# A change to a kernel

A Trainium2 kernel in raw Bass. Each change is traced through the code before it is run; then its result is given, and at the end why.

## The inputs

From the reference program:

~~~python
D_MODEL = 1024
BATCH = 1
SEQ = 1024
DEPTH = 2
DEC_BATCH = 8
DEC_SEQ = 4
PAST_LEN = 2048
PAGE_SIZE = 128
N_EVEN = (DEPTH + 1) // 2
N_ODD = DEPTH // 2
H_A = 4
DK_A = D_MODEL // 16
DV_A = D_MODEL // 8
CHUNK_RET = 128
H_B = 4
DH_B = D_MODEL // 16
DV_B = 2 * DH_B
Q_BLOCK = 128
H_C = 4
DK_C = D_MODEL // 8
DV_C = D_MODEL // 4
GATE_RANK = 16
GATE_TAU = 16.0
CHUNK_GLA = 64
D_FF = ((8 * D_MODEL // 3 + 127) // 128) * 128
CONV_W = 3
ROPE_THETA = 10000.0
EPS = 1e-6
AB_WIDTHS = (H_A * DK_A, H_A * DK_A, H_A * DV_A, H_A * DV_A, H_B * 2 * DH_B, H_B * 2 * DH_B, H_B * DV_B)
MIX_AB = H_A * DV_A + H_B * DV_B
C_WIDTHS = (H_C * DK_C, H_C * DK_C, H_C * DV_C, H_C * DV_C, GATE_RANK)
MIX_C = H_C * DV_C
kernel_name = 'hybrid_retention_diffattn_gla_convffn_step'
~~~

The reference program's inputs, by name, type and shape:

~~~text
x_prompt: float32 [1, 1024, 1024]
x_sample: float32 [8, 4, 1024]
cache_k: float32 [1, 160, 128, 4, 128]
cache_v: float32 [1, 160, 128, 4, 128]
state_ret: float32 [1, 8, 4, 64, 128]
state_gla: float32 [1, 8, 4, 128, 256]
state_conv: float32 [2, 8, 2, 5632]
page_table: int32 [8, 16]
c_prompt: float32 [1, 1024]
c_sample: float32 [8, 1024]
w_ada: float32 [2, 1024, 6144]
b_ada: float32 [2, 6144]
g_pre_mix: float32 [2, 1024]
g_post_mix: float32 [2, 1024]
g_pre_ffn: float32 [2, 1024]
g_post_ffn: float32 [2, 1024]
w_in_ab: float32 [1, 1024, 3072]
w_out_ab: float32 [1, 1024, 1024]
lam_q1: float32 [1, 64]
lam_k1: float32 [1, 64]
lam_q2: float32 [1, 64]
lam_k2: float32 [1, 64]
g_diff: float32 [1, 128]
w_in_c: float32 [1, 1024, 3088]
w_gate_c: float32 [1, 16, 512]
b_gate_c: float32 [1, 512]
g_gla: float32 [1, 256]
w_out_c: float32 [1, 1024, 1024]
w_up: float32 [2, 1024, 5632]
conv_w: float32 [2, 3, 5632]
conv_b: float32 [2, 5632]
w_down: float32 [2, 2816, 1024]
~~~

## The kernel

This version passes the check below. Parts that the changes do not touch are left out, as marked.

~~~python
from contextlib import ExitStack
import numpy as np
import concourse.bass as bass
from concourse import mybir
F32 = mybir.dt.float32
F32R = mybir.dt.float32r
I32 = mybir.dt.int32
ALU = mybir.AluOpType
ACT = mybir.ActivationFunctionType
AX = mybir.AxisListType
LN_EXP = "natural_log_exp_and_others"
P = 128
D = 1024
KB = D // P
SEQ = 1024
NB = 8
NS = 4
TS = NB * NS
T = SEQ + TS
# ... lines 20 to 22 left out
CH = 128
NCH = SEQ // CH
TILES = NCH + 1
H = 4
# ... lines 27 to 41 left out
    at, n = {}, 0
# ... lines 43 to 46 left out
        at[name] = (n, n + w)
# ... lines 48 to 57 left out
class Kit:
    def __init__(self, nc, stack, tag, spare=None):
        self.nc, self.stack, self.tag, self.spare, self.used = nc, stack, tag, spare, 0
    def sb(self, name, shape, dt=F32):
        n = int(np.prod(shape[1:]))
        if self.spare is not None and dt != F32R and self.used + n <= self.spare.shape[1]:
            view = self.spare[0:shape[0], self.used:self.used + n]
            self.used += n
            if dt != F32:
                view = view.bitcast(dt)
            names = "abcd"[:len(shape) - 1]
            return view.rearrange(f"p ({' '.join(names)}) -> p {' '.join(names)}",
                                  **dict(zip(names[1:], shape[2:]))) if len(shape) > 2 else view
        return self.stack.enter_context(self.nc.sbuf_tensor(f"{self.tag}_{name}", shape, dt))
# ... lines 72 to 74 left out
    def sem(self, name):
        Kit.taken.append(self.nc.alloc_semaphore(f"{self.tag}_{name}"))
        return Kit.taken[-1]
# ... lines 78 to 84 left out
        self.eng, self.sem, self.n, self.base = eng, sem, 0, 0
# ... lines 86 to 106 left out
        block = stack.enter_context(nc.Block())
        @block.sync
        def _(sp):
            sp.dma_start(g.const[:], consts).then_inc(landed, 16)
            sp.dma_start(g.vec[:], vecs).then_inc(landed, 16)
            for i, v in enumerate(g.lam_in):
                sp.dma_start(lam_rows[:, i, :], v.to_broadcast([P, 64])).then_inc(landed, 16)
        @block.vector
        def _(dve):
            nc.vector.memset(g.ones[:], 1.0)
            nc.vector.memset(g.eps[:], EPS)
            dve.wait_ge(landed, 96)
            chain = Seq(dve, ch)
            for i in range(2):
                chain.link(nc.vector.tensor_tensor(prod[:, i, :], lam_rows[:, 2 * i, :], lam_rows[:, 2 * i + 1, :],
                                                   ALU.mult))
            chain.link(nc.vector.tensor_reduce(out=dots[:], in_=prod[:], axis=AX.X, op=ALU.add))
            gd = g.vcol("g_diff")
            chain.link(nc.vector.tensor_scalar(gd, gd, 1.0 - LAM_INIT, None, ALU.mult))
            dve.wait_ge(ex, 1)
            chain.link(nc.vector.tensor_tensor(g.lam[:, 0:1], exps[:, 0:1], exps[:, 1:2], ALU.subtract))
            chain.link(nc.vector.tensor_scalar(g.lam[:, 1:2], g.lam[:, 0:1], LAM_INIT, -1.0, ALU.add, ALU.mult))
        @block.scalar
        def _(act):
            act.wait_ge(ch, 3)
            nc.scalar.activation(exps[:], dots[:], ACT.Exp).then_inc(ex, 1)
# ... lines 133 to 190 left out
def stage_modulation(nc, g, w_ada, cT_dram, n_units):
    with ExitStack() as stack:
        k = Kit(nc, stack, "ada")
        cT = k.sb("cT", [P, KB, C9])
        c_in, zeroed, silu, dv = k.sem("c_in"), k.sem("zeroed"), k.sem("silu"), k.sem("dv")
        ada = Modulation(nc, g, k, w_ada, 0)
        block = stack.enter_context(nc.Block())
        @block.sync
        def _(sp):
            sp.dma_start(cT[:], cT_dram).then_inc(c_in, 16)
            for n in range(n_units):
                if n >= 2:
                    sp.wait_ge(ada.multiplied, n - 1)
                ada.load(sp, n, n % 2)
        @block.scalar
        def _(act):
            ada.start_scalar(act)
            act.wait_ge(c_in, 16)
            act.wait_ge(zeroed, 1)
            nc.scalar.activation(g.silu_c[:, :, 0:C9], cT[:], ACT.Silu).then_inc(silu, 1)
            for n in range(n_units):
                ada.take(act, n)
        @block.tensor
        def _(pe):
            ada.start_tensor(pe)
            pe.wait_ge(silu, 1)
            for n in range(n_units + 1):
                if n < n_units:
                    ada.multiply(pe, n, n % 2, 16 * (n // 2 + 1))
                if n:
                    ada.turn(pe, n - 1)
        @block.vector
        def _(dve):
            nc.vector.memset(g.silu_c[:], 0.0).then_inc(zeroed, 1)
            ada.start_vector(dve)
            for n in range(n_units):
                ada.add(dve, n)
            dve.wait_ge(ada.added, n_units + 1)
            ada.finish(Seq(dve, dv), 0, range(n_units * BA // KB))
# ... lines 230 to 247 left out
        block = stack.enter_context(nc.Block())
# ... lines 249 to 258 left out
        at = {}
# ... lines 260 to 309 left out
        def _(sp):
            for n in range(NP):
                sp.dma_start(x[n][:], x_in[:, :, n * W:(n + 1) * W]).then_inc(x_landed[n], 16)
            if y is not None:
                for n in range(NP):
                    sp.wait_ge(dv, at[("x", n)])
                    sp.dma_start(x_out[:, :, n * W:(n + 1) * W], x[n][:]).then_inc(x_stored, 16)
                sp.wait_ge(x_stored, 16 * NP)
# ... lines 318 to 357 left out
        def _(pe):
            for j in range(len(jobs)):
                pe.wait_ge(squared, j + 1)
                if j >= NSL:
                    pe.wait_ge(logged, j - NSL + 1)
                for b in range(KB):
                    last = nc.tensor.matmul(ss[j % NSL][:, 0:W], g.ones[:], sq[j % NSL][:, b, :],
                                            start=(b == 0), stop=(b == KB - 1))
                last.then_inc(summed, 1)
        if pre is not None:
            @block.gpsimd
            def _(pool):
                for n in range(NP):
                    pool.wait_ge(scaled, n + 1)
                    nc.gpsimd.tensor_tensor(piece(g.ahi, n), hf[n % NSL][:], bc(g.ones[:, 0:1, None], [P, KB, W]),
                                            ALU.mult).then_inc(hid, 1)
# ... lines 374 to 411 left out
        block = stack.enter_context(nc.Block())
        @block.sync
        def _(sp):
            for u in range(2):
                sp.dma_start(st[u][:], w[u]).then_inc(landed[u], 16)
            with sp.Fori(1, n_units // 2) as i:
                for u in range(2):
                    sp.wait_ge(made, i * 2 + (u - 1))
                    sp.dma_start(st[u][:], w[i * 2 + u]).then_inc(landed[u], 16)
        @block.gpsimd
        def _(pool):
            split_units(nc, pool, g, n_units // 2, st, hi, lo, landed, made, used,
                        lambda i, u: i * 2 + (u + 1), pc)
        @block.tensor
        def _(pe):
            pe.sem_inc(used, 2)
            with pe.Fori(0, n_units // 2) as i:
                for u in range(2):
                    pe.wait_ge(made, i * 2 + (u + 1))
                    pe.wait_ge(taken, i * 2 + (u + 1))
                    for n in range(NT):
                        last = three_passes(nc, acc[u][:, n, 0:TT],
                                            lambda kk: hi[u][:, kk * P:(kk + 1) * P],
                                            lambda kk: lo[u][:, kk * P:(kk + 1) * P],
                                            lambda kk: third(g.ahi, n)[:, kk, :],
                                            lambda kk: third(g.alo, n)[:, kk, :], KB)
                    last.then_inc(used, 1)
        @block.vector
        def _(dve):
            split_first(nc, None, dve, st, hi, lo, landed, made, pc)
# ... lines 442 to 459 left out
class State:
    def __init__(self, nc, stack):
        def sb(name, shape, dt=F32):
            return stack.enter_context(nc.sbuf_tensor(name, shape, dt))
# ... lines 464 to 469 left out
    def col(self, name):
        return cols(self.const, name)
# ... lines 472 to 480 left out
def stage_project(nc, g, tag, spare, w, rotated, plain, dst, w_ada=None, ada_first=0):
    (n_rot, rot_out), (n_plain, plain_out) = rotated, plain
    passes = n_rot + n_plain
    with ExitStack() as stack:
# ... lines 485 to 505 left out
        block = stack.enter_context(nc.Block())
# ... lines 507 to 509 left out
        def _(sp):
            for u in range(2):
                sp.dma_start(st[u][:], w[u]).then_inc(landed[u], 16)
            with sp.Fori(1, passes) as i:
                for u in range(2):
                    sp.wait_ge(made, i * 2 + (u - 1))
                    sp.dma_start(st[u][:], w[i * 2 + u]).then_inc(landed[u], 16)
        @block.gpsimd
        def _(pool):
            split_units(nc, pool, g, passes, st, hi, lo, landed, made, summed,
                        lambda i, u: i * DEPTH + (u + 1) * TILES, pc)
# ... lines 521 to 600 left out
        def _(act):
# ... lines 602 to 609 left out
            def finish(i, rotate):
# ... lines 611 to 613 left out
                for q in range(DEPTH):
# ... lines 615 to 629 left out
                    if rotate:
                        act.wait_ge(turned, i * DEPTH + (q + 1 + NR))
                        nc.scalar.activation(dst[:, bass.ds(i * 4 + 2 * u, 2), t * P:t * P + r],
                                             turn[q % 2][:, :, 0:r], ACT.Copy).then_inc(copied, 1)
# ... lines 634 to 649 left out
def stage_tail(nc, g, tag, l, gated, weights, gate, w_out, w, y, x_in, x_mid, x_out, conv_in, conv_out, room,
# ... lines 651 to 663 left out
    with ExitStack() as stack:
# ... lines 665 to 702 left out
        tap, prod, lod, zeroed = k.sem("tap"), k.sem("prod"), k.sem("lo"), k.sem("zeroed")
# ... lines 704 to 711 left out
        block = stack.enter_context(nc.Block())
        def S(u):
# ... lines 714 to 795 left out
        def _(pool):
            pool.wait_ge(m.t_made, 2 * NT)
            for n in range(NT):
                pool.wait_ge(m.x_stored[n], 16)
            nc.gpsimd.memset(y[:], 0.0).then_inc(zeroed, 1)
        @block.tensor
        def _(pe):
# ... lines 803 to 876 left out
            thirds(S(0), 0, (1,)).then_inc(first_done, 1)
# ... lines 878 to 885 left out
            thirds(S(0), 0, (2,)).then_inc(used, 1)
            thirds(S(1), 1, (2,)).then_inc(used, 1)
            pe.wait_ge(up_taken, 1)
            thirds(S(2), 0, (2,)).then_inc(used, 1)
# ... lines 890 to 973 left out
        def _(act):
            nc.scalar.preload_act_table_set(LN_EXP)
            def round_unit(u, i=0):
                act.wait_ge(landed[u % 2], i * 48 + 16 * (u // 2 + 1))
                act.wait_ge(used, i * 6 + (u + 1))
                nc.scalar.activation(hi[u % NSL][:], st[u % 2][:], ACT.Copy).then_inc(rounded, 1)
# ... lines 980 to 993 left out
            def head_hi(j):
                act.wait_ge(h_mixed, j + 1)
                nc.scalar.activation(pair(g.ahi, j), pair(y, j), ACT.Copy).then_inc(h_hi, 1)
# ... lines 997 to 1001 left out
            def take_first(q):
                n, u = divmod(q, FIRST)
                act.wait_ge(used if n else firsts, NSL + u + 1 if n else u + 1)
                cols_ = slice(n * TT, (n + 1) * TT)
# ... lines 1006 to 1112 left out
            nc.scalar.activation(up[0][:, 2:2 + T01].rearrange("p (n t) -> p n t", n=2), acc[0][:, 0:2, 0:TT],
                                 ACT.Copy).then_inc(first_taken, 1)
# ... lines 1115 to 1117 left out
            def hidden(n, j, first, used_a, used_b, down_used, rounds, odd, i=0):
                for x in range(2):
# ... lines 1120 to 1129 left out
                    nc.scalar.activation(samples(up[x])[:, None, :, 0:2], cin[:, bass.ds(c, 1), :, :],
                                         ACT.Copy).then_inc(up_taken, 1)
# ... lines 1132 to 1148 left out
                nc.scalar.activation(ghi[j][:, SEQ:T].rearrange("p (b t) -> p b t", t=NS),
                                     samples(cv[0])[:, :, 2:], ACT.Copy).then_inc(hid, 1)
# ... lines 1151 to 1193 left out
            def next_first(q):
# ... lines 1195 to 1197 left out
                nc.scalar.activation(third(y, n)[:, u, :], bank[:, q % 6, 0:TT], ACT.Copy).then_inc(n_taken, 1)
# ... lines 1199 to 1231 left out
        def _(dve):
# ... lines 1233 to 1258 left out
            def add_first(q):
                n, u = divmod(q, FIRST)
                cols_ = slice(n * TT, (n + 1) * TT)
# ... lines 1262 to 1445 left out
            dve.wait_ge(zeroed, 1)
            with dve.Fori(1, PAIRS - 1) as i:
# ... lines 1448 to 1473 left out
QA, QB, KA, KBK = 0, 2, 6, 8
# ... lines 1475 to 1477 left out
def load_pages(sp, ids, q, cache):
    return [sp.value_load(ids[0:1, bass.ds(q * NPG + j, 1)], min_val=0, max_val=cache.shape[0] - 1) for j in range(NPG)]
def load_page(sp, cache, page, order, dst, j):
    return sp.dma_start(dst[:, j:j + 1], cache[bass.ds(page, 1)].rearrange(order))
def stage_retention(nc, g, qkT, rot, val, o, state_in, state_out, sstate_out, pages, ids, cache_k, kt):
    with ExitStack() as stack:
        k = Kit(nc, stack, "ret")
# ... lines 1485 to 1492 stand in the diff
        ps_s = [k.ps(f"ps_s{z}", [P, H, CH]) for z in range(2)]
# ... lines 1494 to 1500 stand in the diff
        def v_src(at, n):
            return val[VA_GROUP:VA_GROUP + 2, at, :].rearrange("g p f -> p g f")
        @block.sync
        def _(sp):
            def load(z, at):
                sp.dma_start(v[z][:].rearrange("p (g h) e -> p g (h e)", g=2), v_src(at, CH)).then_inc(v_in[z], 16)
                sp.dma_start(kn[z][:], rot[KA_GROUP, at, :]).then_inc(v_in[z], 16)
            for z in range(2):
                load(z, slice(z * CH, (z + 1) * CH))
            with sp.Fori(1, NCH // 2) as i:
                for z in range(2):
                    sp.wait_ge(deltaed, i * 2 + (z + 1))
                    load(z, bass.ds(i * 2 * CH + z * CH, CH))
            sp.wait_ge(stated, NCH + 1)
            sp.dma_start(state_out, S[:]).then_inc(state_stored, 16)
            sp.wait_ge(state_stored, 16)
        @block.scalar
        def _(act):
            act.sem_inc(copied, 2)
            with act.Fori(0, NCH // 2) as i:
                for z in range(2):
# ... lines 1522 to 1527 stand in the diff
                                         ACT.Copy).then_inc(copied, 1)
        @block.tensor
        def _(pe):
# ... lines 1531 to 1540 stand in the diff
                for z in range(2):
                    score(i, z)
                for z in range(2):
                    pe.wait_ge(v_in[z], i * 32 + 32)
                    pe.wait_ge(masked, i * 2 + (z + 1))
                    pe.wait_ge(stated, i * 2 + (z + 1))
# ... lines 1547 to 1553 stand in the diff
                        last = nc.tensor.matmul(ps_d[64 * (h % 2):64 * (h % 2) + 64, 0, (h // 2) * DV:(h // 2 + 1) * DV],
                                                ks[z][:, h * 64:(h + 1) * 64], v[z][:, h, :], start=True, stop=True)
# ... lines 1556 to 1563 stand in the diff
            with dve.Fori(0, NCH // 2) as i:
                for z in range(2):
# ... lines 1566 to 1576 stand in the diff
                                            bc(g.col("deck")[:, :, None], [P, H, 64]), ALU.mult)
                    dve.wait_ge(scored, i * 2 + (z + 3))
                    nc.vector.tensor_tensor(sm[z][:], ps_s[z][:], g.col("decay").rearrange("p (h i) -> p h i", h=H),
                                            ALU.mult).then_inc(masked, 1)
                for z in range(2):
                    dve.wait_ge(deltaed, i * 2 + (z + 3))
                    for b in range(2):
                        last = nc.vector.scalar_tensor_tensor(
                            out=S[:, b, :], in0=S[:, b, :], scalar=g.col("decc")[:, b:b + 1],
                            in1=ps_d[:, 0, b * DV:(b + 1) * DV], op0=ALU.mult, op1=ALU.add)
                    last.then_inc(stated, 1)
    with ExitStack() as stack:
# ... lines 1589 to 1591 left out
        zeroed = k.sem("zeroed")
        kn = k.sb("kn", [TS, 256])
        ks = k.sb("ks", [P, 256])
        qz = k.sb("qz", [P, H, TS])
        qd = k.sb("qd", [P, H, TS])
        sm = k.sb("sm", [TS, H, TS])
        ss = k.sb("ss", [P, NB, 2, DV])
        ps_s = k.ps("ps_s", [TS, H, TS])
        ps_o = k.ps("ps_o", [P, H, TS])
        ps_d = k.ps("ps_d", [P, 2, NB, DV])
        landed, out_done, ids_in, keys_in = (k.sem(x) for x in ("landed", "out_done", "ids_in", "keys_in"))
        qready, scored, masked, summed, deltaed, stated, dv = (
            k.sem(x) for x in ("qready", "scored", "masked", "summed", "deltaed", "stated", "dv"))
        block = stack.enter_context(nc.Block())
        @block.sync
        def _(sp):
            sp.dma_start(v[:].rearrange("p (g h) e -> p g (h e)", g=2),
                         val[VA_GROUP:VA_GROUP + 2, SEQ:T, :].rearrange("g p f -> p g f")).then_inc(landed, 16)
            sp.dma_start(kn[:], rot[KA_GROUP, SEQ:T, :]).then_inc(landed, 16)
            sp.dma_start(ss[:], state_in).then_inc(landed, 16)
            sp.dma_start(ids[:], pages.rearrange("b p -> (b p)")[None, :]).then_inc(ids_in, 16)
            sp.wait_ge(ids_in, 16)
            for j, page in enumerate(load_pages(sp, ids, 0, cache_k)):
                load_page(sp, cache_k, page, "o p h k -> p o h k", kt[j // GP], j % GP).then_inc(keys_in, 16)
            sp.wait_ge(stated, 1)
            sp.dma_start(sstate_out, ss[:]).then_inc(out_done, 16)
            sp.wait_ge(out_done, 16)
            sp.wait_ge(keys_in, 16 * NPG)
        @block.gpsimd
        def _(pool):
            for x in (ks, vm):
                nc.gpsimd.memset(x[:], 0.0).then_inc(zeroed, 1)
        @block.tensor
        def _(pe):
            pe.wait_ge(qready, 1)
            for h in range(H):
                last = nc.tensor.matmul(ps_s[:, h, :], qkT[:, KA + h // 2, SEQ:T], qz[:, h, :], start=True, stop=True)
            last.then_inc(scored, 1)
            pe.wait_ge(landed, 48)
            pe.wait_ge(masked, 1)
# ... lines 1632 to 1644 left out
        def _(dve):
# ... lines 1646 to 1649 left out
            last.then_inc(qready, 1)
            dve.wait_ge(qready, 1)
            nc.vector.tensor_tensor(qd[:], qz[:], g.col("sdecq").rearrange("p (h i) -> p h i", h=H), ALU.mult)
            dve.wait_ge(landed, 48)
            dve.wait_ge(zeroed, 2)
            nc.vector.tensor_tensor(ks[0:TS].rearrange("p (h d) -> p h d", h=H), kn[:].rearrange("p (h d) -> p h d", h=H),
                                    bc(g.col("sdeck")[0:TS, :, None], [TS, H, 64]), ALU.mult)
            for b in range(NB):
                nc.vector.tensor_scalar(vm[0:TS, :, b, :], v[:], g.col("bmask")[0:TS, b:b + 1], None, ALU.mult)
            dve.wait_ge(scored, 1)
            nc.vector.tensor_tensor(sm[:], ps_s[:], g.col("sdecay")[0:TS].rearrange("p (h i) -> p h i", h=H),
                                    ALU.mult).then_inc(masked, 1)
            dve.wait_ge(deltaed, 1)
            for b in range(2):
                last = nc.vector.scalar_tensor_tensor(out=ss[:, :, b, :], in0=ss[:, :, b, :],
                                                      scalar=g.col("sdecc")[:, b:b + 1], in1=ps_d[:, b, :, :],
# ... lines 1666 to 1668 left out
        def _(act):
            act.wait_ge(summed, 1)
            nc.scalar.activation(o[:, 0:H, SEQ:T], ps_o[:], ACT.Copy)
# ... lines 1672 to 1674 left out
        block = stack.enter_context(nc.Block())
        @block.sync
        def _(sp):
            for dst, src in pairs:
                sp.dma_start(dst, src).then_inc(stored, 16)
            sp.wait_ge(stored, 16 * len(pairs))
def stage_attention(nc, g, qkT, cache_k, cache_v, ids, kt, val, o):
    SC = 64 ** -0.5
    STEPS = 2 * NCH
    G = PG
    ROWS = 2 * H * NS
    SPP = NB * NCH // (H * NCH)
    SEQS = 2 * SPP
    WIN = STEPS // SEQS
    BT = 4
# ... lines 1690 to 1696 stand in the diff
        mx, nm, sums, rs = (k.sb(x, [P, 2]) for x in ("mx", "nm", "sums", "rs"))
        ps_s = k.ps("ps_s", [P, 2, SEQ])
# ... lines 1699 to 1705 stand in the diff
        vn = k.sb("vn", [NS, H * DV])
        cqz = k.sb("cqz", [P, H * (ROWS + 2 * NS)])
        ckn = k.sb("ckn", [P, H, NS])
        cp = k.sb("cp", [P, GP * PAGE])
        cpn = k.sb("cpn", [P, NS])
# ... lines 1711 to 1722 left out
        c_zeroed, c_qready, c_scored, c_maxed, c_exped, c_sums, c_turned, c_pready = (
            k.sem(f"c_{x}") for x in ("zeroed", "qready", "scored", "maxed", "exped", "sums", "turned", "pready"))
        c_diff, c_rexp, c_weighted, c_summed, c_wcol, c_scaled, c_picked, c_copied, c_dv = (
            k.sem(f"c_{x}") for x in ("diff", "rexp", "weighted", "summed", "wcol", "scaled", "picked", "copied", "dv"))
        block = stack.enter_context(nc.Block())
        W_COL, PICK = slice(0, 1), 16
        NEW_T, M_ROW, S_ROW, NEW = slice(0, P), slice(P, 2 * P), slice(2 * P, 3 * P), slice(3 * P, 3 * P + NS)
        def batches(s):
            return s % NCH // BT + 1
        PASS_BT = sum(batches(s) for s in range(STEPS))
        def batch_at(s):
            return sum(batches(x) for x in range(s))
        def new_cols(i, r):
            return bass.ds(i * (SEQS * NS) + (SEQ + r * NS), NS)
        @block.sync
        def _(sp):
# ... lines 1739 to 1741 left out
            def values(q, page):
                sp.wait_ge(c_summed, q + 1)
                sp.dma_start(vn[:].rearrange("t (g f) -> t g f", g=2), val[VB_GROUP:VB_GROUP + 2,
                             bass.ds(q * NS + SEQ, NS), :].rearrange("g t f -> t g f")).then_inc(vn_in, 16)
# ... lines 1746 to 1748 left out
                sp.sem_inc(k_in[n], 16 * GP)
            values(0, load_pages(sp, ids, 0, cache_v))
            with sp.Fori(1, NB) as q:
                page = load_pages(sp, ids, q, cache_k)
                sp.wait_ge(c_scored, q + 1)
# ... lines 1754 to 1774 stand in the diff
            pe.sem_inc(turned, PASS_BT)
            pe.sem_inc(summed, STEPS)
            pe.sem_inc(c_scored, 1)
# ... lines 1778 to 1792 stand in the diff
                pe.wait_ge(aready, i * PASS_BT + (batch_at(s) + c + 1))
                for j in range(c * BT, min(c * BT + BT, s % NCH + 1)):
                    last = nc.tensor.transpose(ps_t[:, j % BT, :], p[s % 3][:, j * CH:(j + 1) * CH], g.ident())
                last.then_inc(turned, 1)
            def product(i, s):
                u, qb = divmod(s, NCH)
                if qb == 0:
                    pe.wait_ge(v_in[u], i * 16 + 16)
                pe.wait_ge(aready, i * PASS_BT + (batch_at(s + 1) + 1))
                pe.wait_ge(copied, i * STEPS + (s + 1))
                for j in range(qb + 1):
                    last = nc.tensor.matmul(ps_o[:, 0:CH], v[u][:, j, :], aT[s % 2][:, j, :],
                                            start=(j == 0), stop=(j == qb))
# ... lines 1806 to 1840 left out
                n = G - 1
                nc.tensor.matmul(bank_b[n * ROWS:(n + 1) * ROWS, :], cpnT[:, n * ROWS:(n + 1) * ROWS], vn[:],
                                 start=False, stop=True).then_inc(c_summed, 1)
            def cached_picks(i, r):
                pe.wait_ge(c_scaled, i * SEQS + (r + 2))
                for h in range(H):
                    last = nc.tensor.matmul(bank_a[:, PICK + h * NS:PICK + (h + 1) * NS], os_[:, h * DV:(h + 1) * DV],
                                            g.col("sel")[:, h * NS:(h + 1) * NS], start=True, stop=True)
                last.then_inc(c_picked, 1)
            with pe.Fori(0, H // 2) as i:
                for s in range(STEPS + 3):
                    if s < STEPS:
                        score(i, s)
                    if 2 <= s < STEPS + 2:
                        for c in range(batches(s - 2)):
                            turn(i, s - 2, c)
                    if s < STEPS:
                        (cached_scores, cached_turns, cached_products, cached_picks)[s % WIN](i, s // WIN)
                    if s >= 3:
                        product(i, s - 3)
        @block.vector
        def _(dve):
            start = Seq(dve, c_zeroed)
            start.link(nc.vector.memset(cqz[:], 0.0))
            maps = g.col("maps")[0:1]
# ... lines 1866 to 1868 left out
            def masked_max(i, s):
                qb = s % NCH
                L = (qb + 1) * CH
                for m in range(2):
                    link = i * (LINKS * STEPS) + (LINKS * s + 2 * m)
                    diag = ps_s[:, m, qb * CH:L]
                    dve.wait_ge(scored, i * (2 * STEPS) + (2 * s + m + 5))
                    nc.vector.tensor_tensor(diag, diag, g.col("causal"), ALU.add).then_inc(dv, 1)
                    dve.wait_ge(dv, link + 1)
                    nc.vector.tensor_reduce(out=mx[:, m:m + 1], in_=ps_s[:, m, 0:L], axis=AX.X, op=ALU.max)\
                        .then_inc(dv, 1)
                    dve.wait_ge(dv, link + 2)
                    dve.wait_ge(exped, i * (2 * STEPS) + (2 * s + m + 1))
                    nc.vector.tensor_scalar(nm[:, m:m + 1], mx[:, m:m + 1], -SC, None, ALU.mult).then_inc(maxed, 1)
            def mix(i, s):
                L = (s % NCH + 1) * CH
                link = i * (LINKS * STEPS) + (LINKS * s + 4)
                dve.wait_ge(exped, i * (2 * STEPS) + (2 * s + 4))
# ... lines 1887 to 1889 left out
                mine = p[s % 3][:, 0:L]
                nc.vector.tensor_scalar(mine, mine, rs[:, 0:1], None, ALU.mult).then_inc(dv, 1)
                dve.wait_ge(dv, link + 3)
                nc.vector.scalar_tensor_tensor(out=mine, in0=p2[:, 0:L], scalar=rs[:, 1:2], in1=mine, op0=ALU.mult, op1=ALU.add).then_inc(mixed, 1)
# ... lines 1894 to 1960 left out
        def _(act):
            act.sem_inc(exped, 2)
# ... lines 1963 to 1966 left out
            def exps(i, s):
                L = (s % NCH + 1) * CH
# ... lines 1969 to 1973 left out
                if s:
                    act.wait_ge(mixed, i * STEPS + s)
                for m in range(2):
                    act.wait_ge(maxed, i * (2 * STEPS) + (2 * s + m + 1))
                    nc.scalar.activation((p[s % 3], p2)[m][:, 0:L], ps_s[:, m, 0:L], ACT.Exp, scale=SC,
                                         bias=nm[:, m:m + 1], accum_out=sums[:, m:m + 1]).then_inc(exped, 1)
            def take_turned(i, s, c):
                act.wait_ge(turned, i * PASS_BT + (PASS_BT + batch_at(s) + c + 1))
                if c == 0:
                    act.wait_ge(summed, i * STEPS + (s + 1 + STEPS - 2))
                n = min(BT, s % NCH + 1 - c * BT)
                nc.scalar.activation(aT[s % 2][:, c * BT:c * BT + n, :], ps_t[:, 0:n, :], ACT.Copy).then_inc(aready, 1)
            def take_product(i, s):
                u, qb = divmod(s, NCH)
                act.wait_ge(summed, i * STEPS + (s + 1 + STEPS))
                nc.scalar.activation(o[:, bass.ds(i * 2 + (H + u), 1), qb * CH:(qb + 1) * CH], ps_o[:, None, 0:CH],
                                     ACT.Copy).then_inc(copied, 1)
# ... lines 1991 to 1995 left out
            def cached_take(i, r):
                act.wait_ge(c_turned, i * SEQS + (r + 2))
                nc.scalar.activation(cpT[:].rearrange("p j r -> p (j r)"), bank_a[:], ACT.Copy)
                nc.scalar.activation(cpnT[:], bank_b[0:NS, NEW_T], ACT.Copy).then_inc(c_pready, 1)
                act.wait_ge(c_diff, i * SEQS + (r + 1))
                nc.scalar.activation(erow[:], erow[:], ACT.Exp, scale=SC).then_inc(c_rexp, 1)
            def cached_scale(i, r):
                act.wait_ge(c_wcol, i * SEQS + (r + 2))
                act.wait_ge(c_summed, i * SEQS + (r + 2))
                nc.scalar.activation(os_[:], bank_b[:], ACT.Copy, scale=cw[:]).then_inc(c_scaled, 1)
            with act.Fori(0, H // 2) as i:
                for u in range(2):
                    act.wait_ge(summed, i * STEPS + (u + 1) * NCH)
# ... lines 2009 to 2024 left out
def stage_gate(nc, g, w_a, w_gate, scan_mask, b):
    RANK = 16
    with ExitStack() as stack:
# ... lines 2028 to 2032 left out
        zeroed, w_in = k.sem("zeroed"), k.sem("w_in")
# ... lines 2034 to 2041 left out
        block = stack.enter_context(nc.Block())
        @block.sync
        def _(sp):
            sp.dma_start(w[:], w_a).then_inc(w_in, 16)
            sp.dma_start(mask[:], scan_mask).then_inc(landed, 16)
            sp.wait_ge(zeroed, 1)
            sp.dma_start(wg[0:RANK, :], w_gate).then_inc(landed, 16)
        @block.gpsimd
        def _(pool):
            nc.gpsimd.memset(wg[:], 0.0).then_inc(zeroed, 1)
            nc.gpsimd.memset(aT[:], 0.0).then_inc(zeroed, 1)
# ... lines 2053 to 2070 left out
        def _(act):
            nc.scalar.preload_act_table_set(LN_EXP)
            act.wait_ge(summed, 1)
            act.wait_ge(zeroed, 2)
            nc.scalar.activation(by_thirds(aT[0:RANK, None, :]), acc[:, :, 0:TT], ACT.Copy).then_inc(taken, 1)
# ... lines 2076 to 2110 left out
def stage_gla(nc, g, qk, b, levels, v_dram, o, state_out, ahead):
    NL = len(LEVELS)
    IT = 1.0 / TAU
    DG = 256
    with ExitStack() as stack:
# ... lines 2116 to 2120 left out
        ek, eq, kd, qe, kc, kdT, attT, attF = (
# ... lines 2122 to 2125 left out
        S = k.sb("S", [P, H, DG])
        gram = [k.ps(f"gram{z}", [P, H, CH]) for z in range(2)]
        ps_t = k.ps("ps_t", [P, H, CH])
        ps_o = k.ps("ps_o", [P, 2 * H, CH])
        ps_d = k.ps("ps_d", [P, H, DG])
        v_in, lv_in, zeroed, out_done = k.sem("v_in"), k.sem("lv_in"), k.sem("zeroed"), k.sem("out_done")
        subbed, level_exped, k_exped, q_exped, l_exped, scaled, grammed, selected, kcopied, fixed = (
# ... lines 2133 to 2136 left out
        block = stack.enter_context(nc.Block())
# ... lines 2138 to 2143 left out
        def _(sp):
            sp.dma_start(lv[:], levels).then_inc(lv_in, 16)
            for dst, src in ahead:
                sp.dma_start(dst, src).then_inc(ahead_in, 16)
            with sp.Fori(0, NCH) as i:
                sp.wait_ge(deltaed, i + 1)
                sp.dma_start(v[:], v_dram[:, bass.ds(i * CH, CH), :].rearrange("h p e -> p h e")).then_inc(v_in, 16)
            sp.wait_ge(ahead_in, 16 * len(ahead))
            sp.wait_ge(stated, NCH + 1)
            sp.dma_start(state_out, S[:]).then_inc(out_done, 16)
            sp.wait_ge(out_done, 16)
        @block.gpsimd
        def _(pool):
            with pool.Fori(0, NCH) as i:
                bt = chunk(b, i)
                for l, s in enumerate(LEVELS):
                    n = CH // (2 * s)
                    bh, eh = halves(bt, s), halves(E[l][:], s)
                    ref = bc(bh[:, :, :, 0, s - 1:s], [P, H, n, s])
                    pool.wait_ge(scaled, i * NL + (l + 1))
                    pool.sem_inc(opened, 1)
                    nc.gpsimd.tensor_tensor(eh[:, :, :, 0, :], ref, bh[:, :, :, 0, :], ALU.subtract)
                    nc.gpsimd.tensor_tensor(eh[:, :, :, 1, :], bh[:, :, :, 1, :], ref, ALU.subtract).then_inc(subbed, 1)
                pool.wait_ge(kd_made, i + 1)
                pool.sem_inc(opened, 1)
                nc.gpsimd.tensor_tensor(ek[:], bc(bt[:, :, CH - 1:CH], [P, H, CH]), bt, ALU.subtract).then_inc(subbed, 1)
        @block.scalar
        def _(act):
# ... lines 2172 to 2186 left out
            def keys(c):
                act.wait_ge(grammed, c * NG + NG)
                nc.scalar.activation(kc[:], chunk(qk, c)[:, H:2 * H], ACT.Copy).then_inc(kcopied, 1)
            def fix_scores(c):
                act.wait_ge(selected, c * NG + (NG + 2))
                act.wait_ge(summed, c + 1)
                nc.scalar.activation(attF[:], attT[:], ACT.Copy).then_inc(fixed, 1)
            def take(c):
                act.wait_ge(turned, c + 2)
                act.wait_ge(deltaed, c + 1)
                nc.scalar.activation(kdT[:], ps_t[:], ACT.Copy).then_inc(kd_taken, 1)
                act.wait_ge(summed, c + 2)
                nc.scalar.activation(chunk(o, c), ps_o[:], ACT.Copy).then_inc(copied, 1)
# ... lines 2200 to 2216 left out
        def _(pe):
# ... lines 2218 to 2221 left out
            def scores(c, l):
# ... lines 2223 to 2225 left out
                else:
                    pe.wait_ge(kcopied, c + 1)
# ... lines 2228 to 2276 left out
        def _(dve):
            nc.vector.memset(S[:], 0.0)
            nc.vector.memset(attT[:], 0.0).then_inc(zeroed, 1)
            dve.wait_ge(zeroed, 1)
# ... lines 2281 to 2302 left out
            def select(c, l):
# ... lines 2304 to 2308 left out
                nc.vector.copy_predicated(attT[:], bc(lv[:, l, None, :], [P, H, CH]), gram[l % 2][:]).then_inc(selected, 1)
# ... lines 2310 to 2334 left out
def stage_gla_samples(nc, g, qk, b, levels, picks, v, ss, o, state_out):
    IT = 1.0 / TAU
    DG = 256
    LV = [l for l, s in enumerate(LEVELS) if 2 * s <= NS]
    with ExitStack() as stack:
# ... lines 2340 to 2343 left out
        zeroed = k.sem("zeroed")
# ... lines 2345 to 2354 left out
        ps_o = k.ps("ps_o", [P, 2 * H, TS])
        ps_d = k.ps("ps_d", [P, NB, DG])
        landed, dv, exped, grammed, turned, taken, summed, deltaed, done, decayed, out_done = (
            k.sem(x) for x in ("landed", "dv", "exped", "grammed", "turned", "taken", "summed", "deltaed", "done",
                               "decayed", "out_done"))
        block = stack.enter_context(nc.Block())
        at = {}
# ... lines 2362 to 2367 left out
        def _(sp):
            sp.dma_start(lv[:], levels).then_inc(landed, 16)
            sp.dma_start(pick[:], picks).then_inc(landed, 16)
            for h in range(H):
                sp.wait_ge(done, h + 1)
                sp.dma_start(state_out[:, :, h, :], ss[:, :, h, :]).then_inc(out_done, 16)
            sp.wait_ge(out_done, 16 * H)
# ... lines 2375 to 2382 left out
        def _(dve):
# ... lines 2384 to 2397 left out
            dve.wait_ge(exped, 1)
# ... lines 2399 to 2412 left out
            for h in range(H):
                if h < 2:
                    dve.wait_ge(zeroed, h + 2)
# ... lines 2416 to 2424 left out
        def _(pool):
            for x in (kdT, *vm):
                nc.gpsimd.memset(x[:], 0.0).then_inc(zeroed, 1)
        @block.scalar
        def _(act):
# ... lines 2430 to 2433 left out
            nc.scalar.activation(eq[:], bt, ACT.Exp, scale=IT).then_inc(exped, 1)
            act.wait_ge(turned, 1)
            act.wait_ge(zeroed, 1)
            nc.scalar.activation(kdT[0:TS], ps_t[:], ACT.Copy).then_inc(taken, 1)
            for h in range(H):
                act.wait_ge(state_read, h + 1)
                nc.scalar.activation(read[:, h], ps_d[:, 2 * h:2 * h + 2, :], ACT.Copy).then_inc(read_taken, 1)
# ... lines 2441 to 2478 left out
def decoder_step(nc, a, outs):
# ... lines 2480 to 2485 left out
    with ExitStack() as life:
        g = State(nc, life)
        g.lam_in = [a[n] for n in ("lam_q1", "lam_k1", "lam_q2", "lam_k2")]
        def sb(stack, name, shape, dt=F32):
            return stack.enter_context(nc.sbuf_tensor(name, shape, dt))
# ... lines 2491 to 2503 left out
        with ExitStack() as first:
            with ExitStack() as projections:
# ... lines 2506 to 2508 left out
                qkT = sb(first, "qkT", [P, 12, T])
# ... lines 2510 to 2586 left out
    block, token = np.divmod(np.arange(P)[:, None], TS)
# ... lines 2588 to 2614 left out
def lay_out(i):
# ... lines 2616 to 2631 left out
    qa, ka, va, ga, qb, kb, vb = np.split(w, [256, 512, 1024, 1536, 2048, 2560], axis=1)
# ... lines 2633 to 2680 left out
~~~

## The check

Each version is built for the chip and then run in the instruction-level simulator with its race detector on. The run must end, and the outputs must be finite and agree with the reference within bounds. A version can fail by a data race, a semaphore race, a deadlock, NaN or inf, wrong values, a read of memory that it has not written, or a refusal by the build. The simulator fills memory that was never written with NaN and refuses most reads of bytes that still belong to an earlier tile. The race detector takes semaphore waits and drains, with what follows from them, as order. Queue order serves between TensorE's matmuls and transposes, except in the row-tile case below; on another engine it does not order a compute instruction's write after an earlier compute instruction's read, whatever the distance. It also counts as data races, when nothing orders them, two engines on one PSUM bank and 32-partition quadrant, reads included; two matmuls from different row tiles of one tiling mode into one bank and quadrant; and two Pool instructions in which different Q7 cores both read or both write the same 16 partitions, the cores being counted from each operand's start partition. A wait on an engine's compute instruction covers its earlier compute instructions. Most reads of SBUF or PSUM bytes last written under another tensor's name are refused, padding included.

## Change 1, to the kernel above

~~~diff
--- before.py
+++ after.py
@@ -1485,8 +1485,8 @@
         v = [k.sb(f"v{z}", [P, H, DV]) for z in range(2)]
         kn = [k.sb(f"kn{z}", [P, 256]) for z in range(2)]
         kc = [k.sb(f"kc{z}", [P, 2, CH]) for z in range(2)]
-        qz = [k.sb(f"qz{z}", [P, H, CH]) for z in range(2)]
-        qd = [k.sb(f"qd{z}", [P, H, CH]) for z in range(2)]
+        qd = [k.sb(f"qd{z}", [P, 2, CH]) for z in range(2)]
+        qc = [k.sb(f"qc{z}", [P, 2, CH]) for z in range(2)]
         ks = [k.sb(f"ks{z}", [P, 256]) for z in range(2)]
         sm = [k.sb(f"sm{z}", [P, H, CH]) for z in range(2)]
         S = k.sb("S", [P, 2, DV])
@@ -1494,7 +1494,7 @@
         ps_o = [k.ps(f"ps_o{z}", [P, H, CH]) for z in range(2)]
         ps_d = k.ps("ps_d", [P, 2, 4 * DV])
         v_in = [k.sem(f"v_in{z}") for z in range(2)]
-        zeroed, kcopied, qready, scored, masked = (k.sem(x) for x in ("zeroed", "kcopied", "qready", "scored", "masked"))
+        zeroed, kcopied, scored, masked = (k.sem(x) for x in ("zeroed", "kcopied", "scored", "masked"))
         summed, deltaed, stated, copied = (k.sem(x) for x in ("summed", "deltaed", "stated", "copied"))
         state_stored = k.sem("state_stored")
         block = stack.enter_context(nc.Block())
@@ -1522,6 +1522,8 @@
                     act.wait_ge(scored, i * 2 + (z + 1))
                     nc.scalar.activation(kc[z][:], qkT[:, KA:KA + 2, bass.ds(i * 2 * CH + z * CH, CH)],
                                          ACT.Copy).then_inc(kcopied, 1)
+                    nc.scalar.activation(qc[z][:], qkT[:, QA:QA + 2, bass.ds(i * 2 * CH + z * CH, CH)],
+                                         ACT.Copy).then_inc(kcopied, 1)
                 for z in range(2):
                     act.wait_ge(summed, i * 2 + (z + 1))
                     nc.scalar.activation(o[:, 0:H, bass.ds(i * 2 * CH + z * CH, CH)], ps_o[z][:],
@@ -1531,10 +1533,10 @@
             pe.sem_inc(scored, 2)
             pe.sem_inc(deltaed, 2)
             def score(i, z):
-                pe.wait_ge(kcopied, i * 2 + (z + 1))
-                pe.wait_ge(qready, i * 2 + (z + 1))
+                pe.wait_ge(kcopied, i * 4 + (2 * z + 2))
                 for h in range(H):
-                    last = nc.tensor.matmul(ps_s[z][:, h, :], kc[z][:, h // 2, :], qz[z][:, h, :],
+                    half_ = slice(64 * (h % 2), 64 * (h % 2) + 64)
+                    last = nc.tensor.matmul(ps_s[z][:, h, :], kc[z][half_, h // 2, :], qc[z][half_, h // 2, :],
                                             start=True, stop=True)
                 last.then_inc(scored, 1)
             with pe.Fori(0, NCH // 2) as i:
@@ -1547,7 +1549,8 @@
                     pe.wait_ge(copied, i * 2 + (z + 1))
                     for h in range(H):
                         nc.tensor.matmul(ps_o[z][:, h, :], v[z][:, h, :], sm[z][:, h, :], start=True, stop=False)
-                        last = nc.tensor.matmul(ps_o[z][:, h, :], S[:, h // 2, :], qd[z][:, h, :],
+                        half_ = slice(64 * (h % 2), 64 * (h % 2) + 64)
+                        last = nc.tensor.matmul(ps_o[z][:, h, :], S[half_, h // 2, :], qd[z][half_, h // 2, :],
                                                 start=False, stop=True)
                     last.then_inc(summed, 1)
                     for h in range(H):
@@ -1556,8 +1559,6 @@
                     last.then_inc(deltaed, 1)
         @block.vector
         def _(dve):
-            for z in range(2):
-                nc.vector.memset(qz[z][:], 0.0)
             nc.vector.memset(S[:], 0.0).then_inc(zeroed, 1)
             dve.wait_ge(zeroed, 1)
             dve.sem_inc(stated, 1)
@@ -1566,11 +1567,9 @@
                     at = bass.ds(i * 2 * CH + z * CH, CH)
                     dve.wait_ge(deltaed, i * 2 + (z + 1))
                     for s in range(2):
-                        last = nc.vector.tensor_copy(qz[z][64 * s:64 * s + 64, s::2, :],
-                                                     qkT[64 * s:64 * s + 64, QA:QA + 2, at])
-                    last.then_inc(qready, 1)
-                    dve.wait_ge(qready, i * 2 + (z + 1))
-                    nc.vector.tensor_tensor(qd[z][:], qz[z][:], g.col("decq").rearrange("p (h i) -> p h i", h=H), ALU.mult)
+                        nc.vector.tensor_tensor(
+                            qd[z][64 * s:64 * s + 64], qkT[64 * s:64 * s + 64, QA:QA + 2, at],
+                            g.col("decq")[64 * s:64 * s + 64].rearrange("p (h i) -> p h i", h=H)[:, s::2, :], ALU.mult)
                     dve.wait_ge(v_in[z], i * 32 + 32)
                     nc.vector.tensor_tensor(ks[z][:].rearrange("p (h d) -> p h d", h=H),
                                             kn[z][:].rearrange("p (h d) -> p h d", h=H),
@@ -1690,7 +1689,6 @@
     with ExitStack() as stack:
         k = Kit(nc, stack, "att")
         v = [k.sb(f"v{u}", [P, NCH, DV]) for u in range(2)]
-        qz = [k.sb(f"qz{z}", [P, 2, CH]) for z in range(2)]
         p = [k.sb(f"p{z}", [P, SEQ]) for z in range(3)]
         p2 = k.sb("second", [P, SEQ])
         aT = [k.sb(f"aT{z}", [P, NCH, CH]) for z in range(2)]
@@ -1699,7 +1697,7 @@
         ps_t = k.ps("ps_t", [P, BT, CH])
         ps_o = k.ps("ps_o", [P, 512])
         v_in = [k.sem(f"v_in{u}") for u in range(2)]
-        zeroed, qready, scored, maxed, exped = (k.sem(x) for x in ("zeroed", "qready", "scored", "maxed", "exped"))
+        scored, maxed, exped = (k.sem(x) for x in ("scored", "maxed", "exped"))
         mixed, turned, aready, summed, copied, dv = (
             k.sem(x) for x in ("mixed", "turned", "aready", "summed", "copied", "dv"))
         vt = [k.sb(f"vt{n}", [P, GP, H * DV]) for n in range(G)]
@@ -1754,21 +1752,6 @@
                 for n in range(G):
                     load(n, cache_k, page, "o p h k -> p o h k", kt[n], k_in[n])
                 values(q, page)
-        @block.gpsimd
-        def _(pool):
-            for z in range(2):
-                last = nc.gpsimd.memset(qz[z][:], 0.0)
-            last.then_inc(zeroed, 1)
-            pool.wait_ge(zeroed, 1)
-            with pool.Fori(0, H // 2) as i:
-                for s in range(STEPS):
-                    u, qb = divmod(s, NCH)
-                    pool.wait_ge(scored, i * (2 * STEPS) + (2 * s + 2))
-                    for m in range(2):
-                        last = nc.gpsimd.tensor_copy(
-                            qz[s % 2][64 * m:64 * m + 64, m:m + 1, :],
-                            qkT[64 * m:64 * m + 64, bass.ds(i * 2 + (QB + u), 1), qb * CH:(qb + 1) * CH])
-                    last.then_inc(qready, 1)
         @block.tensor
         def _(pe):
             pe.sem_inc(scored, 4)
@@ -1778,15 +1761,18 @@
             pe.sem_inc(c_summed, 1)
             def score(i, s):
                 u, qb = divmod(s, NCH)
-                pe.wait_ge(qready, i * STEPS + (s + 1))
-                for m in range(2):
-                    pe.wait_ge(exped, i * (2 * STEPS) + (2 * s + m + 1))
-                    for a in range(0, (qb + 1) * CH, 512):
-                        b = min(a + 512, (qb + 1) * CH)
-                        last = nc.tensor.matmul(ps_s[:, m, a:b], qz[s % 2][:, m, :],
-                                                qkT[:, bass.ds(i * 2 + (KBK + u), 1), a:b].rearrange("p o k -> p (o k)"),
-                                                start=True, stop=True)
-                    last.then_inc(scored, 1)
+                L = (qb + 1) * CH
+                def rows_of(m, block_, cols_):
+                    return qkT[64 * m:64 * m + 64, bass.ds(i * 2 + (block_ + u), 1), cols_].rearrange("p o k -> p (o k)")
+                for a in range(0, L, 512):
+                    b = min(a + 512, L)
+                    for m in range(2):
+                        if a == 0:
+                            pe.wait_ge(exped, i * (2 * STEPS) + (2 * s + m + 1))
+                        last = nc.tensor.matmul(ps_s[:, m, a:b], rows_of(m, QB, slice(qb * CH, L)),
+                                                rows_of(m, KBK, slice(a, b)), start=True, stop=True)
+                        if b == L:
+                            last.then_inc(scored, 1)
             def turn(i, s, c):
                 if c == 0:
                     pe.wait_ge(mixed, i * STEPS + (s + 1))
~~~

### Trace

1. Hunks in order.
- Retention buffers: `qz[z]` [128,4,128] goes. `qd[z]` shrinks from [128,4,128] to [128,2,128], and `qc[z]` [128,2,128] is new.
- Retention semaphores: `qready` goes.
- Retention ACT: a second copy per z, from `qkT[:, QA:QA + 2, ...]` into `qc[z]`, also increments `kcopied`.
- Retention PE `score`: it waits `kcopied` at `i * 4 + (2 * z + 2)`. Its operands become the 64-partition halves of `kc` and `qc`, written into `ps_s[z]`.
- Retention PE output: the state matmul reads halves of `S` and `qd`, written into `ps_o[z]`.
- Retention DVE: the memset of `qz` goes, and the copy plus multiply becomes two half multiplies into `qd`.
- Attention buffers: `qz`, `zeroed` and `qready` go.
- Attention Pool block: removed.
- Attention PE `score`: it reads halves of `qkT` directly, with the column loop outside and m inside, into `ps_s[:, m, a:b]`.

2. Retention space. Per partition, `qz` frees 2 x 2048 B and `qd` frees 2 x 1024 B, while `qc` adds 2 x 1024 B. The total shrinks.

3. Does `kcopied` count right? ACT gives 2 per z, hence 4 per trip.
- i=0: z=0 waits 2, z=1 waits 4.
- i=1: waits 6 and 8. i=3 (last): waits 14 and 16, out of 16 in total.
- Only ACT increments it, and a wait on the second copy covers the first. The counts agree.

4. Can `qc[z]` be overwritten while still being read? Its copy follows `act.wait_ge(scored, i * 2 + (z + 1))`, with `pe.sem_inc(scored, 2)` beforehand. At i=0 the values 1 and 2 are met by the seed. At i=1, z=0 needs 3, which is the end of score(0,0). That increment is on the last of the four matmuls. The write-after-read is closed, provided that increment stands for all four.

5. Removed `qready` wait in retention. It covered two things: `qz` for PE, and the DVE read-after-write into `qd`. PE now takes the queries through `kcopied`. DVE now reads `qkT` and the constant directly, so no DVE instruction reads a fresh DVE result there. For PE's read of `qd`, the wait on `masked` at `i * 2 + (z + 1)` comes from a later DVE instruction and covers both halves.

6. Is `qd` reuse safe? DVE waits `deltaed` at `i * 2 + (z + 1)`, seeded with 2. At i=1, z=0 it needs 3, given by the last `ps_d` matmul of (0,0), which comes after the `qd` reads. The middle trip i=2, z=1 needs 6, from (1,1). The old reads are finished.

7. Values and shapes in the half multiply. For s=0, out is `qd[0:64]` [64,2,128], in0 is `qkT[0:64, QA:QA + 2, at]`, and in1 is heads 0 and 2 of `decq`. For s=1, heads 1 and 3 sit on partitions 64-127. PE uses half h % 2 and block h // 2, so h=3 takes partitions 64-127 of block 1 with decay head 3. Both SBUF inputs start in the same quadrant. The old zero rows contributed nothing, so the arithmetic is the same.

8. Where do the retention score matmuls land? `ps_s[z]` is [P, H, CH]: 4 x 128 x 4 B = 2048 B, exactly one bank per z.
- h=0 reads partitions 0-63 of `kc` and `qc`: K=64, row tile at 0. The output has 128 partitions, all four quadrants, columns 0-127.
- h=1 reads partitions 64-127: K=64, row tile at 64. Same bank, same four quadrants, columns 128-255.
- h=2 is back at row 0 and h=3 at row 64.

Both are the same tiling mode, 64 rows by 128 columns. Does anything order h=0 and h=1? The loop body holds only `nc.tensor.matmul(ps_s[z][:, h, :], ...)`. The sole increment follows the loop (`last.then_inc(scored, 1)`), and there is no wait between heads.

The Trainium skill's PSUM page says that different row tiles may not access one bank at the same time, that software must synchronise them, and that the chip raises a collision for two such writes. Disjoint columns do not help, since the rule goes by bank and quadrant. Queue order is excluded across row tiles by the check. The old padded `qz` kept K=128, a single row tile. This pair is therefore unordered at i=0, z=0, whatever the schedule.

9. This leaves step 4 as it is. `scored` on h=3 stands for the other row tile too, since the wait on an engine's compute instruction covers its earlier compute instructions.

10. Retention output matmuls. `ps_o[z]` is also one bank. The sequence is a full K=128 matmul, then K=64 at row 0 (h=0), then a full one, then K=64 at row 64 (h=1). The two K=64 writes share the bank and quadrants with no semaphore between them. The full-height matmul in between is of another tiling mode, and whether it orders them the Trainium skill does not say. The fault in step 8 does not depend on it.

11. Attention score banks. `ps_s` is [P, 2, 1024]: 4096 B per m. m=0 has banks 0-1 of the tensor, m=1 banks 2-3. Row tile 0 writes only m=0 and row tile 64 only m=1. The two row tiles never share a bank, so the same suspicion does not hold here.

12. Attention waits and counts. At s=0, L=128: one a, with m=0 waiting `exped` 1 and m=1 waiting 2, both met by ACT's seed of 2; `scored` rises 4, 5, 6. At s=7, L=1024: a=0 waits 15 and 16, a=512 has no wait, and then m=0 and m=1 increment in that order. DVE expects 2s+m+5 = 19 and 20, equal to 4+14+1 and 4+14+2. ACT's exps of s-1 need only scores already issued, so the moved m=1 wait forms no cycle in the printed lines.

13. Removed Pool block. The waits that go with it guard only `qz`. `qkT` is written before this stage, so reading it directly needs no copy. The left-out lines around 1711-1722 cannot be inspected.

14. Weighing. Semaphore counts, reuse, values and space close. The retention score loop puts row tiles 0 and 64 into the one bank of `ps_s[0]` with nothing between them, on the first trip and on every schedule. The `ps_o` pair is a second, less certain instance. No printed line points to an earlier build refusal or hang. The forecast is a data race in retention, at heads 0 and 1 of the first chunk.

Verdict before the run: it fails with a data race (chance of passing: 4 in 100).

### Result

The version was refused by the build.

~~~text
AssertionError: a register-held lhsT / LDWEIGHTS address is not supported with float32 operands
  line 2503, in decoder_step: stage_attention(nc, g, qkT, a["cache_k"], a["cache_v"], ids, kt, outs["values"], y)
  line 1755, in stage_attention: @block.tensor
  line 1839, in _: score(i, s)
  line 1772, in score: last = nc.tensor.matmul(ps_s[:, m, a:b], rows_of(m, QB, slice(qb * CH, L)),
~~~

## Trying a fix

The build refuses a `float32` matmul whose lhsT address sits in a register. In attention `score(i, s)`, the change made lhsT `rows_of(m, QB, slice(qb * CH, L))`, hence `qkT` indexed by `bass.ds(i * 2 + (block_ + u), 1)`, where i is the `Fori` register. Before, lhsT was the statically placed `qz[s % 2]`, and the register-held `qkT` view stood only as rhs. The repair needs queries at a fixed address: an unpadded copy per step, with `qready` for its read and `scored` for its reuse; both halves stay K=64. The build stopped before retention could be run. There step 8's fault also stands: row tiles 0 and 64 share the bank of `ps_s[z]`, and likewise `ps_o[z]`. Each head parity needs its own bank.

~~~diff
--- before.py
+++ after.py
@@ -1491,6 +1491,6 @@
         sm = [k.sb(f"sm{z}", [P, H, CH]) for z in range(2)]
         S = k.sb("S", [P, 2, DV])
-        ps_s = [k.ps(f"ps_s{z}", [P, H, CH]) for z in range(2)]
-        ps_o = [k.ps(f"ps_o{z}", [P, H, CH]) for z in range(2)]
+        ps_s = [k.ps(f"ps_s{s}", [P, 2, 2, CH]) for s in range(2)]
+        ps_o = [k.ps(f"ps_o{z}", [P, 2, 4, CH]) for z in range(2)]
         ps_d = k.ps("ps_d", [P, 2, 4 * DV])
         v_in = [k.sem(f"v_in{z}") for z in range(2)]
@@ -1527,6 +1527,8 @@
                 for z in range(2):
                     act.wait_ge(summed, i * 2 + (z + 1))
-                    nc.scalar.activation(o[:, 0:H, bass.ds(i * 2 * CH + z * CH, CH)], ps_o[z][:],
-                                         ACT.Copy).then_inc(copied, 1)
+                    for s in range(2):
+                        last = nc.scalar.activation(o[:, s:H:2, bass.ds(i * 2 * CH + z * CH, CH)],
+                                                    ps_o[z][:, s, 0:2, :], ACT.Copy)
+                    last.then_inc(copied, 1)
         @block.tensor
         def _(pe):
@@ -1537,5 +1539,5 @@
                 for h in range(H):
                     half_ = slice(64 * (h % 2), 64 * (h % 2) + 64)
-                    last = nc.tensor.matmul(ps_s[z][:, h, :], kc[z][half_, h // 2, :], qc[z][half_, h // 2, :],
+                    last = nc.tensor.matmul(ps_s[h % 2][:, z, h // 2, :], kc[z][half_, h // 2, :], qc[z][half_, h // 2, :],
                                             start=True, stop=True)
                 last.then_inc(scored, 1)
@@ -1549,7 +1551,8 @@
                     pe.wait_ge(copied, i * 2 + (z + 1))
                     for h in range(H):
-                        nc.tensor.matmul(ps_o[z][:, h, :], v[z][:, h, :], sm[z][:, h, :], start=True, stop=False)
+                        nc.tensor.matmul(ps_o[z][:, h % 2, h // 2, :], v[z][:, h, :], sm[z][:, h, :],
+                                         start=True, stop=False)
                         half_ = slice(64 * (h % 2), 64 * (h % 2) + 64)
-                        last = nc.tensor.matmul(ps_o[z][:, h, :], S[half_, h // 2, :], qd[z][half_, h // 2, :],
+                        last = nc.tensor.matmul(ps_o[z][:, h % 2, h // 2, :], S[half_, h // 2, :], qd[z][half_, h // 2, :],
                                                 start=False, stop=True)
                     last.then_inc(summed, 1)
@@ -1575,7 +1578,10 @@
                                             kn[z][:].rearrange("p (h d) -> p h d", h=H),
                                             bc(g.col("deck")[:, :, None], [P, H, 64]), ALU.mult)
-                    dve.wait_ge(scored, i * 2 + (z + 3))
-                    nc.vector.tensor_tensor(sm[z][:], ps_s[z][:], g.col("decay").rearrange("p (h i) -> p h i", h=H),
-                                            ALU.mult).then_inc(masked, 1)
+                    dve.wait_ge(scored, i * 2 + 4)
+                    for s in range(2):
+                        last = nc.vector.tensor_tensor(
+                            sm[z][:, s::2, :], ps_s[s][:, z, :, :],
+                            g.col("decay").rearrange("p (h i) -> p h i", h=H)[:, s::2, :], ALU.mult)
+                    last.then_inc(masked, 1)
                 for z in range(2):
                     dve.wait_ge(deltaed, i * 2 + (z + 3))
@@ -1690,4 +1696,5 @@
         k = Kit(nc, stack, "att")
         v = [k.sb(f"v{u}", [P, NCH, DV]) for u in range(2)]
+        qs = [k.sb(f"qs{z}", [P, 1, CH]) for z in range(2)]
         p = [k.sb(f"p{z}", [P, SEQ]) for z in range(3)]
         p2 = k.sb("second", [P, SEQ])
@@ -1698,5 +1705,5 @@
         ps_o = k.ps("ps_o", [P, 512])
         v_in = [k.sem(f"v_in{u}") for u in range(2)]
-        scored, maxed, exped = (k.sem(x) for x in ("scored", "maxed", "exped"))
+        qready, scored, maxed, exped = (k.sem(x) for x in ("qready", "scored", "maxed", "exped"))
         mixed, turned, aready, summed, copied, dv = (
             k.sem(x) for x in ("mixed", "turned", "aready", "summed", "copied", "dv"))
@@ -1753,4 +1760,12 @@
                     load(n, cache_k, page, "o p h k -> p o h k", kt[n], k_in[n])
                 values(q, page)
+        @block.gpsimd
+        def _(pool):
+            with pool.Fori(0, H // 2) as i:
+                for s in range(STEPS):
+                    u, qb = divmod(s, NCH)
+                    pool.wait_ge(scored, i * (2 * STEPS) + (2 * s + 2))
+                    nc.gpsimd.tensor_copy(qs[s % 2][:], qkT[:, bass.ds(i * 2 + (QB + u), 1),
+                                                            qb * CH:(qb + 1) * CH]).then_inc(qready, 1)
         @block.tensor
         def _(pe):
@@ -1763,4 +1778,5 @@
                 u, qb = divmod(s, NCH)
                 L = (qb + 1) * CH
+                pe.wait_ge(qready, i * STEPS + (s + 1))
                 def rows_of(m, block_, cols_):
                     return qkT[64 * m:64 * m + 64, bass.ds(i * 2 + (block_ + u), 1), cols_].rearrange("p o k -> p (o k)")
@@ -1770,5 +1786,5 @@
                         if a == 0:
                             pe.wait_ge(exped, i * (2 * STEPS) + (2 * s + m + 1))
-                        last = nc.tensor.matmul(ps_s[:, m, a:b], rows_of(m, QB, slice(qb * CH, L)),
+                        last = nc.tensor.matmul(ps_s[:, m, a:b], qs[s % 2][64 * m:64 * m + 64, 0, :],
                                                 rows_of(m, KBK, slice(a, b)), start=True, stop=True)
                         if b == L:
~~~

Attention's lhsT is static again; slot reuse waits for `scored` 2s+2, the end of step s-2. In retention, each row tile keeps its own banks: two for scores, four for outputs and two for `ps_d`, eight in all. Both z share a score bank, so masking waits for `i * 2 + 4`; PE's `masked` waits close the next overwrite. Risks are the exactly full PSUM, the strided slices, and K=128 writes followed by K=64 accumulation at row 64. Chance of passing: 74 in 100.

The patched version was refused by the build.

~~~text
AssertionError: matmul with a register-addressed operand needs every operand at partition 0; lhsT starts at partition 64
  line 2519, in decoder_step: stage_attention(nc, g, qkT, a["cache_k"], a["cache_v"], ids, kt, outs["values"], y)
  line 1770, in stage_attention: @block.tensor
  line 1855, in _: score(i, s)
  line 1788, in score: last = nc.tensor.matmul(ps_s[:, m, a:b], qs[s % 2][64 * m:64 * m + 64, 0, :],
~~~

### A second try, on top of the first

The first try's cause was right: the refusal over a register-held float32 lhsT is gone. Its patch fell short. The same matmul still has a register-addressed rhs: `rows_of(m, KBK, slice(a, b))` indexes `qkT` with `bass.ds(i * 2 + (block_ + u), 1)`. Such a matmul must have every operand at partition 0, but at m=1 lhsT `qs[s % 2][64 * m:64 * m + 64, 0, :]` starts at partition 64. Its rhs does too. The change's split into halves set this off; the padded form started at 0. To keep the halves, the keys need a fixed address as well. Step s first needs key block qb, so Pool can copy one block per step. `qkT[:, KA, 0:SEQ]`, whose printed reader is retention, can hold them without new SBUF.

~~~diff
--- before.py
+++ after.py
@@ -1765,5 +1765,7 @@
                 for s in range(STEPS):
                     u, qb = divmod(s, NCH)
-                    pool.wait_ge(scored, i * (2 * STEPS) + (2 * s + 2))
+                    pool.wait_ge(scored, i * (2 * STEPS) + (2 * s + (2 if qb else 4)))
+                    nc.gpsimd.tensor_copy(qkT[:, KA:KA + 1, qb * CH:(qb + 1) * CH],
+                                          qkT[:, bass.ds(i * 2 + (KBK + u), 1), qb * CH:(qb + 1) * CH])
                     nc.gpsimd.tensor_copy(qs[s % 2][:], qkT[:, bass.ds(i * 2 + (QB + u), 1),
                                                             qb * CH:(qb + 1) * CH]).then_inc(qready, 1)
@@ -1779,6 +1781,4 @@
                 L = (qb + 1) * CH
                 pe.wait_ge(qready, i * STEPS + (s + 1))
-                def rows_of(m, block_, cols_):
-                    return qkT[64 * m:64 * m + 64, bass.ds(i * 2 + (block_ + u), 1), cols_].rearrange("p o k -> p (o k)")
                 for a in range(0, L, 512):
                     b = min(a + 512, L)
@@ -1787,5 +1787,5 @@
                             pe.wait_ge(exped, i * (2 * STEPS) + (2 * s + m + 1))
                         last = nc.tensor.matmul(ps_s[:, m, a:b], qs[s % 2][64 * m:64 * m + 64, 0, :],
-                                                rows_of(m, KBK, slice(a, b)), start=True, stop=True)
+                                                qkT[64 * m:64 * m + 64, KA, a:b], start=True, stop=True)
                         if b == L:
                             last.then_inc(scored, 1)
~~~

Every operand of the attention score matmul is now static, so halves at partition 64 no longer meet a register address. `qready` covers both Pool copies. At qb=0 Pool waits for `scored` 2s+4, the end of step s-1, before replacing block 0; later blocks are not read by step s-1. Space does not grow. Risks: a later, left-out reader of block `KA`, and retention's race cure, built but not yet run, with its K=128 to K=64 accumulation. Chance of passing: 76 in 100.

The patched version passed the check.

The run confirms that static queries and keys get attention's 64-row halves past both refusals; the patched version was not run on a chip. It cures the fault but gives up the direct read of `qkT`: Pool and `qready` return, without padding. Masking at z=0 now also waits for z=1's scores. No run tested the retention bank split alone. Reusing block `KA` assumes that no left-out line reads its old contents; the outputs agreed.

## Why change 1 failed

Two build rules decide the case, and both come from the messages. A float32 matmul may not take its stationary operand, lhsT, from a register-held address. And where any operand of a matmul is register-addressed, all operands must start at partition 0. Moving only the queries to a static address meets the first rule and still breaks the second at m=1, because the keys keep their register.

In the passing kernel, Pool's `tensor_copy` took the register-held query slice into `qz`, a static buffer, and the zero padding let the matmul run over all 128 partitions from partition 0. A register-held moving operand was therefore legal. Change 1 removed the copy, which broke the first rule, and the padding, which broke the second. A half that starts at partition 64 needs every operand of its matmul static.

On a chip. The build refuses this version, so no program exists and nothing reaches a chip.

The trace in hindsight. Step 13 went wrong: "`qkT` is written before this stage, so reading it directly needs no copy". It tested who writes the bytes, and not whether a register-held float32 slice is legal as the stationary operand, nor whether a register-held operand may go with halves that start at partition 64. Step 14 then stated "No printed line points to an earlier build refusal". The diff itself showed a static operand replaced by a `bass.ds` one. Retention gave a hint too, since it copies keys from `qkT` at a `bass.ds` offset into the static `kc[z]` before using them as the stationary operand.

Steps 8 and 14 made the retention race first and certain, but the race detector needs a built program, so that race was not run. By the PSUM page's rule on row tiles the suspicion stands. The patched version keeps the halves and gives each head parity its own bank. It passed, which fits the rule but does not prove that the split was needed. The `ps_o` writes of K=128 followed by K=64 passed with the row tiles in separate banks. Whether a full-height matmul orders two K=64 writes of different row tiles in one bank, left open in step 10, was not tested. The counts in steps 3, 6 and 12 hold.

To carry over. When a change removes a copy and feeds its source to a matmul, check whether any operand's address now depends on a register, such as a `Fori` index, whether the operands are float32, and whether any operand starts off partition 0. Settle such build rules before ranking any race.
